# A change to a kernel

A Trainium2 kernel in Tile. Each change is traced through the code before it is run; then its result is given, and at the end why.

## The inputs

From the reference program:

~~~python
D_MODEL = 1024
BATCH = 1
SEQ = 1024
DEPTH = 1
N_META = 16
BLOCK = 128
N_PAD = BLOCK - N_META
SB_HEADS = 8
SB_HEAD_DIM = 64
SB_WIDTH = SB_HEADS * SB_HEAD_DIM
SSM_HEADS = 16
SSM_HEAD_DIM = 64
SSM_WIDTH = SSM_HEADS * SSM_HEAD_DIM
SSM_GROUPS = 2
SSM_STATE = 128
CONV_K = 4
CONV_CH = SSM_WIDTH + 2 * SSM_GROUPS * SSM_STATE
MLA_HEADS = 8
Q_LORA = 384
KV_LORA = 256
QK_NOPE = 64
QK_ROPE = 32
V_HEAD = 64
MLA_WIDTH = MLA_HEADS * V_HEAD
ROPE_BASE = 10000.0
MIX_WIDTH = SB_WIDTH + SSM_WIDTH + MLA_WIDTH
D_FF = -(-8 * D_MODEL // (3 * 256)) * 256
IN_SPLITS = (SB_WIDTH, SB_WIDTH, SB_WIDTH, SSM_WIDTH, CONV_CH, SSM_HEADS, Q_LORA, KV_LORA, QK_ROPE)
IN_DIM = 3 * SB_WIDTH + SSM_WIDTH + CONV_CH + SSM_HEADS + Q_LORA + KV_LORA + QK_ROPE
EPS = 1e-6
kernel_name = "hymba_sb_ssd_mla_hybrid"
F32 = jnp.float32
_drawn_inputs = setup_inputs
def setup_inputs(seed: int = 0) -> dict:
    key = jax.random.key(seed)
    ks = jax.random.split(key, 24)
    def dense(k, shape, fan_in):
        return jax.random.normal(k, shape, F32) * fan_in ** -0.5
    def gain(k, shape):
        return 1.0 + 0.02 * jax.random.normal(k, shape, F32)
    dt0 = jnp.exp(jax.random.uniform(ks[6], (DEPTH, SSM_HEADS), F32, math.log(1e-3), math.log(1e-1)))
    return {
        "x": jax.random.normal(ks[0], (BATCH, SEQ, D_MODEL), F32),
        "meta_tokens": jax.random.normal(ks[1], (N_META, D_MODEL), F32),
        "mix_norm_g": gain(ks[2], (DEPTH, D_MODEL)),
        "w_in": dense(ks[3], (DEPTH, D_MODEL, IN_DIM), D_MODEL),
        "conv_w": dense(ks[4], (DEPTH, CONV_K, CONV_CH), CONV_K),
        "conv_b": 0.02 * jax.random.normal(ks[5], (DEPTH, CONV_CH), F32),
        "dt_bias": dt0 + jnp.log(-jnp.expm1(-dt0)),
        "a_log": jnp.log(jax.random.uniform(ks[7], (DEPTH, SSM_HEADS), F32, 1.0, 16.0)),
        "d_skip": gain(ks[8], (DEPTH, SSM_HEADS)),
        "ssm_norm_g": gain(ks[9], (DEPTH, SSM_WIDTH)),
        "q_norm_g": gain(ks[10], (DEPTH, Q_LORA)),
        "w_uq": dense(ks[11], (DEPTH, Q_LORA, MLA_HEADS * (QK_NOPE + QK_ROPE)), Q_LORA),
        "kv_norm_g": gain(ks[12], (DEPTH, KV_LORA)),
        "w_ukv": dense(ks[13], (DEPTH, KV_LORA, MLA_HEADS * (QK_NOPE + V_HEAD)), KV_LORA),
        "w_out": dense(ks[14], (DEPTH, MIX_WIDTH, D_MODEL), MIX_WIDTH),
        "ffn_norm_g": gain(ks[15], (DEPTH, D_MODEL)),
        "w_gate": dense(ks[16], (DEPTH, D_MODEL, D_FF), D_MODEL),
        "w_up": dense(ks[17], (DEPTH, D_MODEL, D_FF), D_MODEL),
        "w_down": dense(ks[18], (DEPTH, D_FF, D_MODEL), D_FF),
        "final_norm_g": gain(ks[19], (D_MODEL,)),
    }
def setup_inputs(seed=0):
    import zlib
    import numpy as np
    out = dict(_drawn_inputs(seed))
    spreads = {}
    factors = {'mix_norm_g': 2.806,
     'conv_b': 3.101,
     'd_skip': 64.0,
     'ssm_norm_g': 15.896,
     'q_norm_g': 8.0,
     'kv_norm_g': 8.0,
     'ffn_norm_g': 4.675,
     'final_norm_g': 8.068}
    for name, (base, spread) in spreads.items():
        noise = np.random.default_rng([zlib.crc32(name.encode()), seed]).standard_normal(out[name].shape)
        drawn = base * np.exp(spread * noise) if base else spread * noise
        out[name] = __import__('jax').numpy.asarray(drawn.astype(out[name].dtype))
    for name, factor in factors.items():
        out[name] = (out[name] * factor).astype(out[name].dtype)
    return out
~~~

## The kernel

This version passes the check below. Parts that the changes do not touch are left out, as marked.

~~~python
import math
from contextlib import ExitStack
import numpy as np
import concourse.bass as bass
import concourse.tile as tile
from concourse import mybir
from concourse.masks import make_identity
from concourse._compat import with_exitstack
F32 = mybir.dt.float32
F32R = mybir.dt.float32r
BF16 = mybir.dt.bfloat16
AF = mybir.ActivationFunctionType
ALU = mybir.AluOpType
AX = mybir.AxisListType
PSUM = bass.MemoryType.PSUM
DRAM = bass.MemoryType.DRAM
D = 1024
KT = D // 128
SEQ = 1024
META = 16
T = SEQ + META
NQ = SEQ // 128
SB_HEADS = 8
MLA_HEADS = 8
SSM_HEADS = 16
CONV_CH = 1536
NCONV = CONV_CH // 128
Q_LORA = 384
KV_LORA = 256
D_FF = 2816
NF = D_FF // 128
NPLAIN = 2
EPS = 1e-6
NEG = -1e30
# ... lines 35 to 40 stand in the diff
    if n <= 512:
        return [(0, n)]
    blocks = i + 1
    if n <= 1024 and blocks <= 7:
        first = (blocks + 1) // 2 if blocks < 7 else 3
        a = 16 + 128 * first
        return [(0, a), (a, n - a)]
    a = 16 + 128 * 2
    return [(0, a), (a, 384), (a + 384, 384)]
@with_exitstack
def tile_hybrid_block(ctx: ExitStack, tc: tile.TileContext, a: dict):
    nc = tc.nc
    act, dve, pool, pe, sp = nc.scalar, nc.vector, nc.gpsimd, nc.tensor, nc.sync
    PE, DVE, ACT, SP = (getattr(mybir.EngineType, e) for e in ("PE", "DVE", "Activation", "SP"))
    def last_on(engine):
        return next(i for i in reversed(nc.cur_bb.bb.instructions) if i.engine == engine)
    def f32(ap):
        return ap.bitcast(F32)
    dram = ctx.enter_context(tc.tile_pool(name="dram", bufs=1, space=DRAM))
    const = ctx.enter_context(tc.tile_pool(name="const", bufs=1))
    wa = ctx.enter_context(tc.tile_pool(name="wa", bufs=2))
    s_vsb = dram.tile([T + 1, 512], F32, name="s_vsb")
    s_osbh = dram.tile([4, 128, SEQ], F32, name="s_osbh")
    s_osbl = dram.tile([4, 128, SEQ], F32, name="s_osbl")
    s_omla = dram.tile([4, 128, SEQ], F32, name="s_omla")
    s_ossm = dram.tile([8, 128, SEQ], F32, name="s_ossm")
    s_h = dram.tile([8, 128, SEQ], F32, name="s_h")
    s_hops = dram.tile([NF // 2, 8, 128, 512], F32, name="s_hops")
    s_w2 = dram.tile([NF // 2, 128, 512], F32, name="s_w2")
    s_hid = dram.tile([2 * NPLAIN, 128, SEQ], F32, name="s_hid")
    s_y = dram.tile([8, 128, SEQ], F32, name="s_y")
    s_xs = dram.tile([NCONV, 128, T], F32, name="s_xs")
    s_ckv = dram.tile([2, 128, T], F32, name="s_ckv")
    s_cq = dram.tile([3, 128, SEQ], F32, name="s_cq")
    s_kr = dram.tile([64, T], F32, name="s_kr")
    s_krot = dram.tile([32, T], F32, name="s_krot")
    s_kn = dram.tile([4, 128, T], F32, name="s_kn")
    s_qn = dram.tile([4, 128, SEQ], F32, name="s_qn")
    s_qr = dram.tile([2, 128, SEQ], F32, name="s_qr")
# ... lines 80 to 85 stand in the diff
    act.copy(identr, scratch[:, 0:128])
    ident = f32(identr)
    ones = const.tile([128, 128], F32, name="ones")
    dve.memset(ones, 1.0)
    halfcol = const.tile([128, 1], F32, name="halfcol")
    dve.memset(halfcol, 0.5)
    mhalf = const.tile([128, 9], F32, name="mhalf")
    dve.memset(mhalf, -0.5)
    sb_mask = const.tile([128, T], F32, name="sb_mask")
    mla_mask = const.tile([128, 512], F32, name="mla_mask")
    for m, base, fill in ((sb_mask, -1, 1.0), (mla_mask, 0, NEG)):
        pool.memset(m, 0.0)
        last = m[:, m.shape[1] - 128 :]
        pool.affine_select(
            out=last, in_=last, pattern=[[-1, 128]], compare_op=ALU.is_ge, fill=fill,
            base=base, channel_multiplier=1,
        )
    gmix = const.tile([128, KT], F32, name="gmix")
    sp.dma_start(gmix, a["gmix"])
    def load_w(src, cols=1024, wp=None, make=None):
        wp = wp or wa
        raw = wp.tile([128, 1024], F32, tag="wraw", bufs=1, name="wraw")
        sp.dma_start(raw[:, :cols], src)
        hi = make("whi") if make else wp.tile([128, 1024], F32R, tag="whi", name="whi")
        act.copy(hi[:, :cols], raw[:, :cols])
        lo = make("wlo") if make else wp.tile([128, 1024], F32R, tag="wlo", name="wlo")
        pool.tensor_tensor(lo[:, :cols], raw[:, :cols], f32(hi[:, :cols]), op=ALU.subtract)
        return hi, lo
    def dense_fm(dpool, w, nkt, m, mov, chunks, evac):
        hi, lo = w
        for c0, n in chunks:
            ps = dpool.tile([128, 512], F32, tag="d", name="d_ps")
            for kt in range(nkt):
                mh, ml = mov(kt, c0, n)
                wh = hi[:, kt * m : (kt + 1) * m]
                wl = lo[:, kt * m : (kt + 1) * m]
                pe.matmul(ps[:m, :n], wh, mh, start=(kt == 0), stop=False)
                pe.matmul(ps[:m, :n], wl, mh, start=False, stop=False)
                pe.matmul(ps[:m, :n], wh, ml, start=False, stop=(kt == nkt - 1))
            with tc.high_priority(offset=1000):
                evac(ps, c0, n)
    def token_rstd(cols, ps, squares, blocks, width, bufs=1):
        for e, (t0, w) in enumerate(blocks):
            for i, sq in enumerate(squares):
# ... lines 130 to 133 left out
        r = cols.tile([128, nb], F32, tag=f"rc{nb}", bufs=bufs, name="rc")
        e0 = 0
        if blocks[0][1] < 128:
            w = blocks[0][1]
            dve.memset(r[:, 0:1], 1.0)
            dve.tensor_scalar(r[:w, 0:1], ps[:w, 0:1], 1.0 / width, EPS, ALU.mult, ALU.add)
            e0 = 1
        dve.tensor_scalar(r[:, e0:nb], ps[:, e0:nb], 1.0 / width, EPS, ALU.mult, ALU.add)
        pool.tensor_tensor(r, r, mhalf[:, :nb], op=ALU.pow)
        return r
    def spread(row, r, blocks, t0):
        for e, (b0, w) in enumerate(blocks):
# ... lines 146 to 148 left out
    dpool = ctx.enter_context(tc.tile_pool(name="dpsum", bufs=2, space=PSUM))
    tp_st = ExitStack()
    tp = tp_st.enter_context(tc.tile_pool(name="tp", bufs=2, space=PSUM))
    def bank():
        return dpool.tile([128, 512], F32, tag="d", name="d_ps")
    hn_stack = ExitStack()
    ctx_sb = ExitStack()
    keep = hn_stack.enter_context(tc.tile_pool(name="keep", bufs=1))
# ... lines 157 to 159 left out
    fl = hn_stack.enter_context(tc.tile_pool(name="fl", bufs=2))
    def fill_tile(tag, name):
        return fl.tile([128, 388 if tag == "craw" else 384], F32, tag=tag, name=name)
    hnp = hn_stack.enter_context(tc.tile_pool(name="hnp", bufs=1))
# ... lines 164 to 166 left out
    p0 = p0_st.enter_context(tc.tile_pool(name="p0", bufs=1))
    ps0 = p0_st.enter_context(tc.tile_pool(name="ps0", bufs=1, space=PSUM))
    sbq = ctx_sb.enter_context(tc.tile_pool(name="sbq", bufs=4, side="right", reuse_waits="tile"))
    sbv = ctx_sb.enter_context(tc.tile_pool(name="sbv", bufs=2, side="right", reuse_waits="tile"))
    xT = p0.tile([128, KT, T], F32, name="xT")
    raws = [sbq.tile([128, 1024], F32, tag=tag, name="raw") for tag in ("KS", "KS", "K", "K")]
    sqs = [sbq.tile([128, 1024], F32, tag="Q", name="sqs") for _ in range(2)]
    def value_tile(name):
        return sbv.tile([128, 2304], F32R, tag="V", name=name)
    def load_x(i, pairs=range(0, KT, 2)):
        c = slice(CH_ALL[i][0], sum(CH_ALL[i]))
        for k in pairs:
            sp.dma_start(xT[:, k : k + 2, c], a["xT"][k : k + 2, :, c].rearrange("k p t -> p k t"))
    def first_weight(raw, src, hi, lo, engines, first_hi=None):
        m = 1024 // len(engines)
        for j, eng in enumerate(engines):
            c = slice(m * j, m * (j + 1))
            sp.dma_start(raw[:, c], src[:, c])
            if first_hi is dve and j == 0:
                dve.tensor_copy(hi[:, c], raw[:, c])
            else:
                act.copy(hi[:, c], raw[:, c])
            eng.tensor_tensor(lo[:, c], raw[:, c], f32(hi[:, c]), op=ALU.subtract)
        return hi, lo
    def first_operands(i):
        c = slice(CH_ALL[i][0], sum(CH_ALL[i]))
        for k in range(KT):
            g = gmix[:, k : k + 1]
            act.activation(HH[k][:, c], xT[:, k, c], AF.Identity, scale=g)
            dve.scalar_tensor_tensor(HL[k][:, c], xT[:, k, c], g, f32(HH[k][:, c]), ALU.mult, ALU.subtract)
    def chunk_squares(i):
        c0, n = CH_ALL[i]
# ... lines 199 to 204 left out
        for k in range(KT):
            x = xT[:, k, c0 : c0 + n]
            act.activation(squares[k], x, AF.Square)
            if k > 0:
                dve.tensor_tensor(acc, acc, squares[k], op=ALU.add)
        return acc
    def chunk_rstd(i, acc):
# ... lines 212 to 214 left out
        with tc.high_priority(offset=200):
# ... lines 216 to 219 left out
            act.copy(row[:, :n], rrow[:, :n])
        return r, row
    def normalise(i, row):
        c0, n = CH_ALL[i]
        c = slice(c0, c0 + n)
        for k in range(KT):
            hn = xT[:, k, c]
            dve.scalar_tensor_tensor(hn, hn, gmix[:, k : k + 1], row[:, :n], ALU.mult, ALU.mult)
            act.copy(HH[k][:, c], hn)
            (pool if k % 2 else dve).tensor_tensor(HL[k][:, c], hn, f32(HH[k][:, c]), op=ALU.subtract)
# ... lines 230 to 233 left out
    def hn_mov(kt, c0, n):
        return HH[kt][:, c0 : c0 + n], HL[kt][:, c0 : c0 + n]
    def hn_real(kt, c0, n):
        return HH[kt][:, META + c0 : META + c0 + n], HL[kt][:, META + c0 : META + c0 + n]
    def meta_tiles(work):
        tiles = [work.tile([128, 256], F32R, tag=f"pm{e}", bufs=1, name="pm") for e in range(2)]
# ... lines 240 to 242 left out
    def weighted_values(tp, pvp, work, j, rows, V, hh, dram_out, pm, base=None):
# ... lines 244 to 252 left out
        def split(pt, n):
            nb = 4 if work is not sbb else 2
            ph = work.tile([128, 512], F32R, tag="ph", bufs=nb, name="ph")
            pl = work.tile([128, 512], F32R, tag="pl", bufs=nb, name="pl")
            act.copy(ph[:, :n], pt[:, :n])
            dve.tensor_tensor(pl[:, :n], pt[:, :n], f32(ph[:, :n]), op=ALU.subtract)
            return ph, pl
        pt = tp.tile([128, 512], F32, tag="tp", name="ptm")
        pe.transpose(pt[:META, 0:128], pe_odd[:, 0:META], ident)
# ... lines 262 to 265 left out
        for g in range(j + 1):
            last = g == j
            pt = tp.tile([128, 512], F32, tag="tp", name="ptg")
            for e in range(2):
                k0 = META + 128 * (2 * g + e)
# ... lines 271 to 277 left out
        half = work.tile([64, 256], F32, tag="half", bufs=1, name="half")
# ... lines 279 to 315 left out
    def load_values(work, src, p, stage):
        cols = slice(128 * p, 128 * (p + 1))
        V = values_tile(work)
        for b0, parts in value_parts():
            raw = stage.tile([128, 5, 2, 64], F32, tag="vst", bufs=1, name="vst")
            for rows, bs in parts:
                dst = slice(b0 + bs.start, b0 + bs.stop)
# ... lines 323 to 327 left out
    def load_value_steps(work, stage, p):
        cols = slice(128 * p, 128 * (p + 1))
        V = values_tile(work)
        last = work.tile([128, 2, NQ], F32, tag="vlast", name="vlast")
        for half in (slice(0, 64), slice(64, 128)):
            for h in range(2):
                c0 = 128 * p + 64 * h
                src = s_vsb[META + 128 :: 128, c0 : c0 + 64].rearrange("b d -> d b")
                sp.dma_start(last[half, h], src)
        for b0, parts in value_parts():
            raw = stage.tile([128, 5, 2, 64], F32, tag="vst", bufs=1, name="vst")
            prev = stage.tile([128, 5, 2, 64], F32, tag="vsp", bufs=1, name="vsp")
            for rows, bs in parts:
                t0, _ = BLOCKS[b0 + bs.start]
                nb, n = bs.stop - bs.start, rows.stop - rows.start
                for dst, r0 in ((raw, 1 + t0), (prev, t0)):
                    src = s_vsb[r0 : r0 + nb * n, cols].rearrange("(b p) (h d) -> p b h d", p=n, h=2)
# ... lines 345 to 373 left out
        act.activation(d1, d1, AF.Exp, scale=-1.0)
# ... lines 375 to 389 left out
    def running_sums(d1):
# ... lines 391 to 403 left out
        for i, (t0, n) in enumerate(CH_ALL):
# ... lines 405 to 411 left out
            src = acs[:, n - 128 * nb : n].rearrange("h (b t) -> h b t", b=nb)
            sp.dma_start(s_sum[3 * i + 3 - nb : 3 * i + 3].rearrange("b h t -> h b t"), src)
    def conv_unit(u):
        lead = 4
        def evac(ps, t0, m):
# ... lines 417 to 422 left out
            for k in range(3):
                back = 3 - k
                skip = max(0, back - (c0 - t0))
# ... lines 426 to 510 left out
        def k_evac(ps, c0, n, row=None):
# ... lines 512 to 518 left out
        def q_evac(ps, c0, n, row=None):
# ... lines 520 to 527 left out
        return [wa.tile([128, 1024], F32R, tag=tag, name=name) for tag in ("whi", "wlo")]
# ... lines 529 to 533 left out
    first = chunk_squares(0)
# ... lines 535 to 553 left out
        c0, n = CH_ALL[i]
# ... lines 555 to 582 left out
    with ctx_sb as st:
        sbb = st.enter_context(tc.tile_pool(name="sbb", bufs=2, side="right", reuse_waits="tile"))
        sc = st.enter_context(tc.tile_pool(name="sc1", bufs=3, space=PSUM, reuse_waits="tile"))
        pvp = st.enter_context(tc.tile_pool(name="pv1", bufs=1, space=PSUM, reuse_waits="tile"))
# ... lines 587 to 624 left out
    def spread_row(row, r, blocks, chunks, scale=1.0):
        for c0, m in chunks:
# ... lines 627 to 632 left out
    ga = ctx.enter_context(tc.tile_pool(name="ga", bufs=1, side="right", reuse_waits="tile"))
    grow = ga.tile([128, T], F32, name="grow")
    with ExitStack() as st:
        la = st.enter_context(tc.tile_pool(name="la", bufs=1, side="right", reuse_waits="tile"))
        p2_st = ExitStack()
        p2 = p2_st.enter_context(tc.tile_pool(name="p2", bufs=2, side="right", reuse_waits="tile"))
        yps = st.enter_context(tc.tile_pool(name="yps", bufs=4, space=PSUM, reuse_waits="tile"))
# ... lines 640 to 644 left out
        def ssd_chunk(c):
# ... lines 646 to 651 left out
            X = p2.tile([128, D], F32, tag="X", name="X")
# ... lines 653 to 668 left out
            for g in range(2):
# ... lines 670 to 673 left out
                L = p2.tile([128, 8, 128], F32, tag="L", name="L")
# ... lines 675 to 688 left out
                if c > 0:
# ... lines 690 to 696 left out
                    def place(h):
                        return yd[64 * (h % 2) : 64 * (h % 2) + 64, 128 * (h // 2) : 128 * (h // 2 + 1)]
                if c < 8:
# ... lines 700 to 704 left out
                    else:
# ... lines 706 to 708 left out
                        dve.tensor_tensor(S[g], S[g], sps, op=ALU.add)
                if c > 0:
                    for h0 in range(0, 8, 2):
                        for h in (h0, h0 + 1):
                            pe.matmul(place(h), old[:, 64 * h : 64 * (h + 1)], ea[:, h, :], start=True, stop=False)
                        for h in (h0, h0 + 1):
                            hh = 8 * g + h
                            pe.matmul(place(h), X[:, hh * 64 : (hh + 1) * 64], L[:, h, :], start=False, stop=True)
                    for j in range(4):
                        x = xs[:, 4 * g + j]
                        dve.scalar_tensor_tensor(
                            x, x, dsk[:, 4 * g + j : 4 * g + j + 1], yd[:, 128 * j : 128 * (j + 1)], ALU.mult, ALU.add
# ... lines 721 to 734 left out
        def latent(src, nt, n, gain, r, blocks, chunks, scale=1.0):
            H, L = [], []
            for u in range(nt):
                raw = row_tile("lraw")
                sp.dma_start(raw[:, :n], src[u])
                hi = la.tile([128, T], F32R, tag="lat", bufs=6, name="lhi")
                lo = la.tile([128, T], F32R, tag="lat", bufs=6, name="llo")
                act.activation(hi[:, :n], raw[:, :n], AF.Copy, scale=gain[:, u : u + 1])
                dve.scalar_tensor_tensor(
                    lo[:, :n], raw[:, :n], gain[:, u : u + 1], f32(hi[:, :n]), ALU.mult, ALU.subtract
                )
                H.append(hi)
                L.append(lo)
            row = la.tile([128, T], F32, tag="lrow", bufs=1, name="lrow")
            spread_row(row, r, blocks, chunks, scale)
            return (lambda kt, c0, m: (H[kt][:, c0 : c0 + m], L[kt][:, c0 : c0 + m])), row
        def scaled_unit(w, nkt, mov, chunks, n, row, dst):
# ... lines 752 to 755 left out
            sp.dma_start(dst, t[:, :n])
# ... lines 757 to 761 left out
        dve.tensor_tensor(kx[0:32], kx[0:32], ky[0:32], op=ALU.add)
        sp.dma_start(s_krot, kx[0:32])
        ck_mov, ck_row = latent(s_ckv, 2, T, gkv, ck_r, BLOCKS, CH_ALL)
        wv = load_w(a["w_v"])
        for b, (t0, w) in enumerate(BLOCKS):
            ps = bank()
            for kt in range(2):
                ch, cl = ck_mov(kt, t0, w)
                ws = slice(512 * kt, 512 * kt + 512)
                pe.matmul(ps[:w], ch, wv[0][:, ws], start=(kt == 0), stop=False)
                pe.matmul(ps[:w], cl, wv[0][:, ws], start=False, stop=False)
                pe.matmul(ps[:w], ch, wv[1][:, ws], start=False, stop=(kt == 1))
            t = row_tile("vtok")
            act.activation(t[:w, :512], ps[:w], AF.Copy, scale=ck_r[:w, b : b + 1])
            act.dma_start(s_v[b, :w], t[:w, :512])
        wk = load_w(a["w_ukv"])
        for p in range(4):
            scaled_unit([x[:, 256 * p : 256 * (p + 1)] for x in wk], 2, ck_mov, CH_ALL, T, ck_row, s_kn[p])
        cq_mov, cq_row = latent(s_cq, 3, SEQ, gq, cq_r, real, CH_REAL, 1.0 / math.sqrt(96.0))
        ct, sn = row_tile("ct"), row_tile("sn")
        sp.dma_start(ct[:, :SEQ], a["q_cos"])
        sp.dma_start(sn[:, :SEQ], a["q_sin"])
        for t in (ct, sn):
            pool.tensor_tensor(t[:, :SEQ], t[:, :SEQ], cq_row[:, :SEQ], op=ALU.mult)
        for p in range(4):
            if p % 2 == 0:
                wq = load_w(a["w_uq"][p // 2], 768)
            scaled_unit([x[:, 384 * (p % 2) : 384 * (p % 2 + 1)] for x in wq], 3, cq_mov, CH_REAL, SEQ, cq_row, s_qn[p])
        wq = load_w(a["w_uq"][2], 768)
        w1, w2 = ([x[:, 384 * e : 384 * (e + 1)] for x in wq] for e in range(2))
        rot = [row_tile("rot") for _ in range(2)]
        for c0, n in CH_SHORT:
            c = slice(c0, c0 + n)
            banks = []
            dense_fm(dpool, w1, 3, 128, cq_mov, [(c0, n)], lambda ps, *_: banks.append(ps))
            dense_fm(dpool, w2, 3, 128, cq_mov, [(c0, n)], lambda ps, *_: banks.append(ps))
            for half, (op, ta, tb) in enumerate(((ALU.subtract, ct, sn), (ALU.add, sn, ct))):
                t = fill_tile("cacc", "rope")
                dve.tensor_tensor(rot[half][:, c], banks[0][:, :n], ta[:, c], op=ALU.mult)
                dve.tensor_tensor(t[:, :n], banks[1][:, :n], tb[:, c], op=ALU.mult)
                dve.tensor_tensor(rot[half][:, c], rot[half][:, c], t[:, :n], op=op)
        for half in range(2):
            sp.dma_start(s_qr[half], rot[half][:, :SEQ])
    def h_tile(name, dt=F32):
        return hp.tile([128, SEQ], dt, tag="h", name=name)
    def hid_tile(name, dt=F32R):
        return hid.tile([128, SEQ], dt, tag="hid", name=name)
    def h_tile(name, dt=F32):
        return hp.tile([128, SEQ], dt, tag="h", name=name)
    with ExitStack() as st:
        ml = st.enter_context(tc.tile_pool(name="ml", bufs=2, side="right", reuse_waits="tile"))
        mr = st.enter_context(tc.tile_pool(name="mr", bufs=2, side="right", reuse_waits="tile"))
        sc = st.enter_context(tc.tile_pool(name="sc4", bufs=3, space=PSUM, reuse_waits="tile"))
        pvp = st.enter_context(tc.tile_pool(name="pv4", bufs=1, space=PSUM, reuse_waits="tile"))
        def mla_load(h):
            p, hr = h // 2, slice(64 * (h % 2), 64 * (h % 2) + 64)
            out = []
            for cols, parts in (
                (SEQ, [(s_qn[p, hr], 0, 64), (s_qr[0, 16 * h : 16 * h + 16], 64, 80), (s_qr[1, 16 * h : 16 * h + 16], 80, 96)]),
                (T, [(s_kn[p, hr], 0, 64), (s_krot, 64, 96)]),
            ):
                raw = ml.tile([128, T], F32, tag="st", name="st")
                for src, r0, r1 in parts:
                    sp.dma_start(raw[r0:r1, :cols], src)
                hi = ml.tile([128, T], F32R, tag=f"hi{cols}", name="mhi")
                lo = ml.tile([128, T], F32R, tag=f"lo{cols}", name="mlo")
                for c in (slice(0, 512), slice(512, cols)):
                    act.copy(hi[:96, c], raw[:96, c])
                    pool.tensor_tensor(lo[:96, c], raw[:96, c], f32(hi[:96, c]), op=ALU.subtract)
                out += [hi, lo]
            return out
        def mla_row(proj, i, total):
            QH, QL, KH, KL = proj
            n_all = META + 128 * (i + 1)
# ... lines 836 to 841 left out
            banks = []
            for x, (c0, n) in enumerate(chunks):
# ... lines 844 to 848 left out
                if last:
                    dve.tensor_tensor_reduce(
                        ps[:, :n], ps[:, :n], mla_mask[:, 512 - n :], -1.0, sm[:, 0:1] if nch == 2 else -NEG,
                        ALU.add, ALU.min, sm[:, x : x + 1],
                    )
                else:
                    dve.tensor_reduce(sm[:, x : x + 1], ps[:, :n], AX.X, ALU.max, negate=True)
                banks.append((ps, c0, n))
            bias = sm[:, nch - 1 : nch]
            if nch > 2:
                bias = sm[:, 3:4]
                dve.tensor_reduce(bias, sm[:, 0:nch], AX.X, ALU.min)
            for x, (ps, c0, n) in enumerate(banks):
                acc = total if nch == 1 else sm[:, 4 + x : 5 + x]
                sign = -1.0 if x == nch - 1 else 1.0
                act.activation(pr[:, c0 : c0 + n], ps[:, :n], AF.Exp, scale=sign, bias=bias, accum_out=acc)
            if nch > 1:
                dve.tensor_reduce(total, sm[:, 4 : 4 + nch], AX.X, ALU.add)
            return pr
        def mla_head(c):
            nonlocal V
            p, h = c // 2, c % 2
            if h == 0:
                V = load_values(mr, s_v, p, ml)
            proj = mla_load(c)
            inv = mr.tile([128, NQ], F32, tag="inv", bufs=2, name="inv")
            for j in range(NQ // 2):
                rows = [mla_row(proj, i, inv[:, i : i + 1]) for i in (2 * j, 2 * j + 1)]
                weighted_values(tp, pvp, mr, j, rows, V, h, s_omla[p, 64 * h : 64 * (h + 1)], pms[j % 2])
                if j == 1 and c == MLA_HEADS - 1:
                    inverse_sums(c, inv, 0, NQ // 2)
            inverse_sums(c, inv, NQ // 2 if c == MLA_HEADS - 1 else 0, NQ)
        def inverse_sums(c, inv, i0, i1):
            n = i1 - i0
            pt = tp.tile([128, 512], F32, tag="tp", name="invt")
            pe.transpose(pt[:n, 0:128], inv[:, i0:i1], ident)
# ... lines 885 to 894 stand in the diff
        h_st = ExitStack()
        hp = h_st.enter_context(tc.tile_pool(name="hp", bufs=8, reuse_waits="tile"))
        gssm = ga.tile([128, KT], F32, name="gssm")
# ... lines 898 to 927 stand in the diff
            for f in range(KT):
                if f % nf == 0:
                    w = load_w(weights[f // nf])
# ... lines 931 to 939 stand in the diff
    def ffn_bank():
        return pp.tile([128, 512], F32, tag="b", name="b_ps")
    def split(hi, lo, value, eng):
        act.copy(hi, value)
        eng.tensor_tensor(lo, value, f32(hi), op=ALU.subtract)
    def sub(out, x, y):
        dve.tensor_tensor(out, x, y, op=ALU.subtract)
    def add(out, x, y, eng=None):
        (eng or dve).tensor_tensor(out, x, y, op=ALU.add)
    UH, UL = {}, {}
    cols = ctx.enter_context(tc.tile_pool(name="cols", bufs=1, side="right", reuse_waits="tile"))
    gffn = cols.tile([128, KT], F32, name="gffn")
    sp.dma_start(gffn, a["ffn_g"])
    gfin = cols.tile([128, KT], F32, name="gfin")
    sp.dma_start(gfin, a["fin_g"])
    hid = ctx.enter_context(tc.tile_pool(name="hid", bufs=9, side="right", reuse_waits="tile"))
    hic = ctx.enter_context(tc.tile_pool(name="hic", bufs=1, side="right", reuse_waits="tile"))
    hib = ctx.enter_context(tc.tile_pool(name="hib", bufs=2, side="right", reuse_waits="tile"))
    tq = ctx.enter_context(tc.tile_pool(name="tq", bufs=10, side="right", reuse_waits="tile"))
    ub_st = ExitStack()
    ub = ub_st.enter_context(tc.tile_pool(name="ub", bufs=5, side="right", reuse_waits="tile"))
    ue = ub_st.enter_context(tc.tile_pool(name="ue", bufs=2, side="right", reuse_waits="tile"))
    uc = ub_st.enter_context(tc.tile_pool(name="uc", bufs=1, side="right", reuse_waits="tile"))
    def q_tile(name):
        return tq.tile([128, 512], F32, tag="q", name=name)
    def row_sums(squares):
        blocks = [(128 * b, 128) for b in range(4)]
        r = token_rstd(cols, bank(), squares, blocks, D, bufs=2)
        return r, blocks
    def row_spread(r, blocks):
        ps = bank()
        spread(ps, r, blocks, 0)
        return ps
    def normed(k, c):
        u = hT[k][:, HALF[c]]
# ... lines 975 to 977 left out
    def hid_tile(name, dt=F32R):
        nonlocal nhid
        pl, bufs = {1: (hic, 1), 2: (hib, 2), 3: (hib, 2)}.get(nhid % 12, (hid, 9))
        nhid += 1
        return pl.tile([128, SEQ], dt, tag="hid", bufs=bufs, name=name)
    def raw_tile(pl, src=None, dt=F32):
        t = pl.tile([128, 1024], dt, tag="raw", bufs={"ub": 5, "ue": 2, "uc": 1}.get(pl.name, 8), name="raw")
        if src is not None:
            sp.dma_start(t, src)
        return t
    def banks4():
        return [ffn_bank(), ffn_bank(), ffn_bank(), bank()]
    def gather(banks, o0, s):
        for o in range(4):
            add(hT[o0 + o][:, s], hT[o0 + o][:, s], banks[o])
    def operand():
        t = hid_tile("op")
        return t[:, HALF[0]], t[:, HALF[1]]
    def u_late(nm, i, value, eng, make):
        t = make(nm, F32R)
        split(t[:, HALF[0]], t[:, HALF[1]], value, eng)
        UH.setdefault(nm, []).append(t[:, HALF[0]])
        UL.setdefault(nm, []).append(t[:, HALF[1]])
    t = [hid_tile("rows") for _ in range(6)]
    rows, inv = [], grow[:, :SEQ]
    homes = [(raw_tile(ue, dt=F32R), raw_tile(ue, dt=F32R)), (t[0], t[1]), (t[4], t[5]), (t[2], t[3])]
    for kt in range(4):
        hi, lo = homes[kt]
        raw = xr_raw() if kt < 3 else None
        for s in HALF if kt == 3 else (slice(0, SEQ),):
            x = raw if kt < 3 else q_tile("rraw")
            sp.dma_start(x, s_omla[kt, :, s])
            for half in range(2):
                sp.dma_start(inv[64 * half : 64 * half + 64, s], s_inv[2 * kt + half, s].partition_broadcast(64))
            eng = pool if kt < 3 else dve
            eng.tensor_tensor(x, x, inv[:, s], op=ALU.mult)
            split(hi[:, s], lo[:, s], x, eng)
        rows.append((hi, lo))
    xr_st.close()
    ws = [load_w(a["w_o1"][3][g], make=hid_tile if g % 2 else None) for g in range(4)]
    loaded = last_on(SP)
    f1_st = ExitStack()
    f1a = f1_st.enter_context(tc.tile_pool(name="f1a", bufs=1, reuse_waits="tile"))
    f1x = f1_st.enter_context(tc.tile_pool(name="f1x", bufs=6, reuse_waits="tile"))
    def f1_tile(pl, tag, bufs, cols=512, dt=F32):
        return pl.tile([128, cols], dt, tag=tag, bufs=bufs, name=tag)
    def load_first(src):
        hi, lo = load_w(src[0])
        return {i + 1: (hi[:, s], lo[:, s]) for i, s in enumerate(HALF)}
    class GateUp:
# ... lines 1028 to 1031 left out
        def load_early(self):
            for src in (a["w_gate"], a["w_up"]):
                raw = wa.tile([128, 1024], F32, tag="wraw", bufs=1, name="wraw")
                sp.dma_start(raw, src[2 * self.p])
                w = {}
                for i in (1, 2):
                    w[i] = f1_tile(f1x, "wh", 6, dt=F32R), f1_tile(f1x, "wl", 6, dt=F32R)
                    split(*w[i], raw[:, HALF[i - 1]], pool)
                self.w.append(w)
        def load(self, first=True):
            for j, src in enumerate((a["w_gate"], a["w_up"])):
                raw = [f1_tile(f1a, "raw", 4, 1024) for _ in range(2)]
                for e in range(2):
                    sp.dma_start(raw[e], src[2 * self.p + e])
                self.raw.append([raw[i][:, s] for i in range(2) for s in HALF])
                if not first:
                    self.w.append({})
                if len(self.w) == 2 or not first:
                    continue
                hi = wa.tile([128, 1024], F32R, tag="whi", name="whi")
                lo = wa.tile([128, 1024], F32R, tag="wlo", name="wlo")
                split(hi, lo, raw[0], pool)
                self.w.append({1: (hi[:, HALF[0]], lo[:, HALF[0]]), 2: (hi[:, HALF[1]], lo[:, HALF[1]])})
        def sums(self):
            if self.p == 0:
                self.s2 = [q_tile("s2") for _ in range(2)]
            else:
                both = wa.tile([128, 1024], F32, tag="wraw", bufs=1, name="s2")
                self.s2 = [both[:, s] for s in HALF]
            for s2, (a11, a12, a21, a22) in zip(self.s2, self.raw):
                sub(a21, a11, a21)
                sub(s2, a22, a21)
                add(a11, s2, a11)
                sub(a12, a12, s2)
        def split_sums(self, which=(6, 5, 7, 3, 4)):
            for i in which:
                for j in range(2):
                    a11, a12, a21, a22 = self.raw[j]
                    hi, lo = f1_tile(f1x, "wh", 6, dt=F32R), f1_tile(f1x, "wl", 6, dt=F32R)
                    split(hi, lo, {6: self.s2[j], 5: a11, 7: a21, 3: a12, 4: a22}[i], (dve, pool)[i in (6, 7, 4) or self.p == 0 and i == 5])
                    self.w[j][i] = hi, lo
        def product(self, i, u, bank, start, stop, part=slice(0, 8)):
            if i in self.before:
                self.before.pop(i)()
            banks, skip = bank, not start
            for j, k in [(j, k) for j in range(2) for k in range(4)][part]:
                hi, lo = self.w[j][i]
                ks = slice(128 * k, 128 * (k + 1))
                pe.matmul(banks[j], hi[:, ks], UH[u][k], start=start and k == 0, stop=False, skip_group_check=skip)
                pe.matmul(banks[j], lo[:, ks], UH[u][k], start=False, stop=False, skip_group_check=skip)
                pe.matmul(banks[j], hi[:, ks], UL[u][k], start=False, stop=stop and k == 3, skip_group_check=skip)
# ... lines 1083 to 1094 left out
        def hid_sums(self, q):
# ... lines 1096 to 1100 left out
            if q == 1:
                into(h[1], h[3], h[1], ALU.subtract)
                self.store(7, h[1])
                into(h[0], h[1], h[0], ALU.add)
                self.store(6, h[0])
                into(h[3], h[3], h[0], ALU.subtract)
                self.store(5, h[3])
            if q == 2:
                into(h[2], h[2], h[0], ALU.subtract)
# ... lines 1110 to 1113 left out
        def top_first(self):
            A = self.A = [ffn_bank() for _ in range(2)]
# ... lines 1116 to 1120 left out
        def top_second(self, part=slice(0, 8)):
# ... lines 1122 to 1150 left out
    NP = NF // 2
# ... lines 1152 to 1157 left out
    def last_rows(f, c):
        ps = (bank, ffn_bank)[c]()
        wh, wl = (x[:, 512 * (f % 2) : 512 * (f % 2 + 1)] for x in ws[f // 2])
        s = HALF[c]
        for kt, (hi, lo) in enumerate(rows):
            ks = slice(128 * kt, 128 * (kt + 1))
# ... lines 1164 to 1166 left out
        with tc.high_priority(offset=1000):
# ... lines 1168 to 1184 left out
    with tc.high_priority(offset=400):
# ... lines 1186 to 1191 left out
    for nm, u, k0 in (("B11", u11, 0), ("B21", u21, 4)):
# ... lines 1193 to 1204 left out
    with tc.high_priority(offset=100):
# ... lines 1206 to 1213 left out
        for w, src in zip(unit.w, (a["w_gate"], a["w_up"])):
            w.update(load_first(src))
    unit.top_first()
    with tc.high_priority(offset=400):
# ... lines 1218 to 1229 left out
    with tc.high_priority(offset=1000):
# ... lines 1231 to 1257 left out
    unit.before = {3: before3, 7: before7, 4: before4}
    unit.rest()
    for p in range(1, NP):
# ... lines 1261 to 1266 left out
        if p == NP - 1:
            ub_st.close()
            fr = ctx.enter_context(tc.tile_pool(name="fr", bufs=1, side="right", reuse_waits="tile"))
# ... lines 1270 to 1272 left out
    fo = ctx.enter_context(tc.tile_pool(name="fo", bufs=1, reuse_waits="tile"))
    f2 = ctx.enter_context(tc.tile_pool(name="f2", bufs=1, reuse_waits="tile"))
# ... lines 1275 to 1280 left out
    def operand():
        nonlocal nop
        t = fo.tile([128, 1024], F32R, tag="op", bufs=4, name="op") if nop % 16 >= 12 else hid_tile("op")
        nop += 1
        return t
    hT = [f2.tile([128, SEQ], F32, name=f"hF{k}") for k in range(KT)]
    both = wa.tile([128, 1024], F32, tag="wraw", bufs=1, name="E1")
    E1 = [t[:, s] for t in (grow, both) for s in HALF]
    pending = []
    def operands(i, p):
        raw = next_raw()
        left = raw[:, HALF[0]]
        a11, a21, a12, a22 = (a["w_down"][2 * p + e][:, s] for e in range(2) for s in HALF)
# ... lines 1294 to 1311 left out
            hi, lo = (wa.tile([128, 1024], F32R, tag=f"w{x}", name=f"w{x}") for x in ("hi", "lo"))
# ... lines 1313 to 1318 left out
    def product(i, banks, start):
        for p in range(NPLAIN, NP):
            hi, lo = operands(i, p)
            hh, hl = hi[:, HALF[1]], lo[:, HALF[1]]
            for o in range(4):
                os = slice(128 * o, 128 * (o + 1))
                first, last = start and p == NPLAIN, p == NP - 1
# ... lines 1326 to 1328 left out
    lo, hi = HALF
# ... lines 1330 to 1354 left out
    for f in range(2 * NPLAIN):
        parts = []
        for src in (a["w_down"][f], s_hid[f]):
# ... lines 1358 to 1363 left out
    def down(o, t0, n):
# ... lines 1365 to 1367 left out
        ps = ffn_bank()[:, :n]
        for e, (w, h) in enumerate(last):
            wh, wl = (x[:, os] for x in w[o // 4])
# ... lines 1371 to 1401 left out
        with tc.high_priority(offset=1000):
# ... lines 1403 to 1412 left out
        with tc.high_priority(offset=100):
# ... lines 1414 to 1421 left out
                t = f2.tile([128, 1024], F32, tag="raw", bufs=8, name="outt")[:, : ng * n].rearrange("p (o t) -> p o t", o=ng)
# ... lines 1423 to 1429 left out
    rstds = wa.tile([128, 1024], F32, tag="wraw", bufs=1, name="rstds")
    r0, _ = last_part(0, 512)
# ... lines 1432 to 1510 left out
~~~

## The check

Each version is built for the chip and then run in the instruction-level simulator with its race detector on. The run must end, and the outputs must be finite and agree with the reference within bounds. A version can fail by a data race, a semaphore race, a deadlock, NaN or inf, wrong values, a read of memory that it has not written, or a refusal by the build. The simulator fills memory that was never written with NaN and refuses most reads of bytes that still belong to an earlier tile. Tile gives a tile its slot at its first write; tiles of one tag take their slots in the order in which the code first writes them, while other ready work may be reordered; a deadlock over slots is found when the kernel is built.

## Change 1, to the kernel above

~~~diff
--- before.py
+++ after.py
@@ -35,6 +35,7 @@
 CH_ALL = [(0, 272), (272, 384), (656, 384)]
 CH_REAL = [(0, 512), (512, 512)]
 CH_SHORT = [(0, 384), (384, 384), (768, 256)]
+HALVES = (slice(0, 512), slice(512, 1024))
 BLOCKS = [(0, META)] + [(META + 128 * b, 128) for b in range(NQ)]
 def key_chunks(i):
     n = 16 + 128 * (i + 1)
@@ -80,6 +81,8 @@
     s_v = dram.tile([9, 128, 512], F32, name="s_v")
     s_sum = dram.tile([9, 16, 128], F32, name="s_sum")
     s_inv = dram.tile([MLA_HEADS, SEQ], F32, name="s_inv")
+    s_wo = dram.tile([4, 2, 128, 1024], F32, name="s_wo")
+    s_to = dram.tile([4, 128, 5, 512], F32, name="s_to")
     scratch = wa.tile([128, 1024], F32, tag="wraw", bufs=1, name="masks")
     make_identity(nc, scratch[:, 0:128])
     identr = const.tile([128, 128], F32R, name="identr")
@@ -885,10 +888,27 @@
             rows = mr.tile([NQ, 128], F32, tag="invr", bufs=1, name="invr")[:n]
             dve.reciprocal(rows, pt[:n, 0:128])
             sp.dma_start(s_inv[c, 128 * i0 : 128 * i1].rearrange("(i p) -> i p", p=128), rows)
+        wsp = hn_stack.enter_context(tc.tile_pool(name="wsp", bufs=4))
+        def weight_sums(quarters, out):
+            a11, a12, a21, a22 = t = [wsp.tile([128, 512], F32, tag="ws", name="ws") for _ in range(4)]
+            for dst, src in zip(t, quarters):
+                sp.dma_start(dst, src)
+            for i, (x, y, op, z) in enumerate(
+                ((a11, a21, ALU.subtract, a21), (a22, a21, ALU.subtract, a22), (a22, a11, ALU.add, a11), (a12, a22, ALU.subtract, a12))
+            ):
+                pool.tensor_tensor(z, x, y, op=op)
+                sp.dma_start(out[i], z)
+        def out_weight_sums(n):
+            op, cols = n // 2, HALVES[n % 2]
+            g1, g2 = a["w_o1"][1], a["w_o1"][2]
+            quarters = [w[:, cols] for w in (g1[op], g2[op], g1[2 + op], g2[2 + op])]
+            weight_sums(quarters, [s_wo[i, op, :, cols] for i in range(4)])
         V = None
         pms = meta_tiles(mr)
         for c in range(MLA_HEADS):
             mla_head(c)
+            if 1 <= c <= 4:
+                out_weight_sums(c - 1)
         gate_r = gate_units()
         spread_row(grow, gate_r, real, CH_REAL)
         hn_stack.close()
@@ -898,30 +918,19 @@
         sp.dma_start(gssm, a["ssm_g"])
         hT = [h_tile(f"hT{k}") for k in range(KT)]
         xr_st = ExitStack()
-        xr = xr_st.enter_context(tc.tile_pool(name="xr", bufs=10, reuse_waits="tile"))
+        xr = xr_st.enter_context(tc.tile_pool(name="xr", bufs=12, reuse_waits="tile"))
         def xr_tile(dt=F32R):
             return xr.tile([128, 1024], dt, tag="raw", name="raw")
         def xr_raw():
             return xr.tile([128, 1024], F32, tag="tmp", bufs=2, name="xraw")
         def out_rows(src, k0, nk, weights):
-            H, L = [], []
-            for kt in range(k0, k0 + nk):
-                hi, lo = xr_tile(), xr_tile()
-                if src is s_ossm:
-                    raw = xr_raw()
-                    sp.dma_start(raw, src[kt])
-                    dve.tensor_tensor(raw, raw, grow[:, :SEQ], op=ALU.mult)
-                    act.activation(hi, raw, AF.Copy, scale=gssm[:, kt : kt + 1])
-                    dve.scalar_tensor_tensor(lo, raw, gssm[:, kt : kt + 1], f32(hi), ALU.mult, ALU.subtract)
-                H.append(hi)
-                L.append(lo)
-            if src is not s_ossm:
-                for c0, n in CH_REAL:
-                    for e in range(nk):
-                        for dst, part in zip((H[e], L[e]), src):
-                            sp.dma_start(f32(dst[:, c0 : c0 + n]), part[k0 + e, :, c0 : c0 + n])
-                for k in range(KT):
-                    sp.dma_start(hT[k], a["xT"][k, :, META:])
+            H, L = [xr_tile() for _ in range(nk)], [xr_tile() for _ in range(nk)]
+            for c0, n in CH_REAL:
+                for e in range(nk):
+                    for dst, part in zip((H[e], L[e]), src):
+                        sp.dma_start(f32(dst[:, c0 : c0 + n]), part[k0 + e, :, c0 : c0 + n])
+            for k in range(KT):
+                sp.dma_start(hT[k], a["xT"][k, :, META:])
             def mov(kt, c0, n):
                 return H[kt][:, c0 : c0 + n], L[kt][:, c0 : c0 + n]
             nf = KT // nk
@@ -931,9 +940,69 @@
                 def evac(ps, c0, n):
                     dve.tensor_tensor(hT[f][:, c0 : c0 + n], hT[f][:, c0 : c0 + n], ps, op=ALU.add)
                 dense_fm(dpool, [x[:, 128 * nk * (f % nf) :] for x in w], nk, 128, mov, CH_REAL, evac)
+        def state_operands():
+            lo, hi = HALVES
+            X = {i: [[xr_tile(), xr_tile()] for _ in range(2)] for i in (1, 2)}
+            for k in range(4):
+                x, y = xr_raw(), xr_raw()
+                z = sb_mask[:, HALVES[k % 2]]
+                for t, kt, i in ((x, k, 1), (y, 4 + k, 2)):
+                    sp.dma_start(t, s_ossm[kt])
+                    dve.scalar_tensor_tensor(t, t, gssm[:, kt : kt + 1], grow[:, :SEQ], ALU.mult, ALU.mult)
+                    h, l = (d[:, HALVES[k % 2]] for d in X[i][k // 2])
+                    act.copy(h, t[:, lo])
+                    dve.tensor_tensor(l, t[:, lo], f32(h), op=ALU.subtract)
+                for out, p, q in ((z, x[:, hi], x[:, lo]), (x[:, lo], y[:, hi], x[:, hi]), (x[:, hi], y[:, hi], z), (y[:, lo], y[:, lo], x[:, hi])):
+                    pool.tensor_tensor(out, p, q, op=ALU.subtract)
+                act.dma_start(s_to[k, :, 0], z)
+                act.dma_start(s_to[k, :, 1:3], y.rearrange("p (o c) -> p o c", o=2))
+                act.dma_start(s_to[k, :, 3:5], x.rearrange("p (o c) -> p o c", o=2))
+            return X
+        def state_rows():
+            X = state_operands()
+            place = {5: 0, 4: 1, 3: 2, 7: 3, 6: 4}
+            g1, g2 = a["w_o1"][1], a["w_o1"][2]
+            def operand(i, parts=range(2)):
+                X.setdefault(i, [])
+                for e in parts:
+                    raw, h, l = xr_raw(), xr_tile(), xr_tile()
+                    src = s_to[2 * e : 2 * e + 2, :, place[i]].rearrange("k p c -> p k c")
+                    sp.dma_start(raw.rearrange("p (k c) -> p k c", k=2), src)
+                    act.copy(h, raw)
+                    (dve, pool)[e].tensor_tensor(l, raw, f32(h), op=ALU.subtract)
+                    X[i].append((h, l))
+            def step(op, banks, i, start, out):
+                src = {1: g1[op], 2: g2[op], 4: g2[2 + op], 7: s_wo[0, op], 6: s_wo[1, op], 5: s_wo[2, op], 3: s_wo[3, op]}
+                wh, wl = load_w(src[i])
+                for e, ps in enumerate(banks):
+                    for k in range(4):
+                        ks = slice(512 * e + 128 * k, 512 * e + 128 * (k + 1))
+                        h, l = (t[:, HALVES[k % 2]] for t in X[i][k // 2])
+                        first, skip = start and k == 0, not start
+                        pe.matmul(ps, wh[:, ks], h, start=first, stop=False, skip_group_check=skip)
+                        pe.matmul(ps, wl[:, ks], h, start=False, stop=False, skip_group_check=skip)
+                        pe.matmul(ps, wh[:, ks], l, start=False, stop=k == 3, skip_group_check=skip)
+                    with tc.high_priority(offset=1000):
+                        for half, c in out:
+                            t = hT[4 * half + 2 * op + e][:, HALVES[c]]
+                            dve.tensor_tensor(t, t, ps, op=ALU.add)
+            operand(6)
+            for n, turn in enumerate(
+                (
+                    ((1, ((0, 1), (1, 0), (1, 1))), (2, ((0, 0),))),
+                    ((6, ((1, 0),)), (5, ((1, 1),)), (3, ((0, 1),))),
+                    ((7, ((1, 1),)), (4, ((1, 0),))),
+                )
+            ):
+                if n > 0:
+                    for i in ((5, 3), (7, 4))[n - 1]:
+                        operand(i)
+                for op in range(2):
+                    banks = [bank(), bank()]
+                    for j, (i, out) in enumerate(turn):
+                        step(op, banks, i, j == 0, out)
         out_rows((s_osbh, s_osbl), 0, 4, a["w_o1"][0])
-        out_rows(s_ossm, 0, 4, a["w_o1"][1])
-        out_rows(s_ossm, 4, 4, a["w_o1"][2])
+        state_rows()
     tp_st.close()
     pp = ctx.enter_context(tc.tile_pool(name="pp", bufs=6, space=PSUM, reuse_waits="tile"))
     HALF = (slice(0, 512), slice(512, 1024))
~~~

### Trace

1. The diff in order:
 - `HALVES` is a module constant, two 512-column slices.
 - `s_wo` [4,2,128,1024] and `s_to` [4,128,5,512] are new DRAM tiles.
 - `wsp` (SBUF, left side, on `hn_stack`, 4 slots of 2 KiB, tag `ws`), `weight_sums` and `out_weight_sums` are new, called after heads 1 to 4.
 - `xr` tag `raw` goes from 10 to 12 slots of 4 KiB; tag `tmp` keeps 2.
 - `out_rows` loses its `s_ossm` branch and keeps the tuple branch.
 - `state_operands` and `state_rows` replace two `out_rows` calls. They touch `s_ossm`, `sb_mask`, `s_to`, `s_wo`, `xr`, `wa`, the two `d` banks and `hT`.

2. Weight side. `quarters` is (g1[op], g2[op], g1[2+op], g2[2+op]). Old `out_rows` took feature f from `weights[f // 2]` at column `512 * (f % 2)`, with g1 holding k 0..3 and g2 holding k 4..7. So a11 and a12 are output half 0, a21 and a22 output half 1. The sums in turn:
 - out[0] = a11-a21
 - out[1] = a22-(a11-a21) = a21+a22-a11
 - out[2] = out[1]+a11 = a21+a22
 - out[3] = a12-out[1]

 Each in-place target is overwritten only after its last needed read: a21 is next used as its new value, and a11 is replaced third and not read fourth. `src` maps 7, 6, 5, 3 to s_wo[0..3]. n=0..3 gives (op, column half) = (0,0),(0,1),(1,0),(1,1), so all of `s_wo` is written before `load_w` reads it.

3. `wsp` slots. Four tiles per call fill four slots. Call 2's loads need call 1's stores and GpSimd ops, all earlier in code order, and call 1 needs nothing from call 2. a12 is stored last and the load that takes its slot waits for that. Can SP stall for ever? Each wait points backwards, so no cycle forms. GpSimd operands are all SBUF fp32, and no PSUM is touched.

4. State side, k=0. x is `s_ossm[0]`, y is `s_ossm[4]`, each multiplied by gssm and `grow`. With b11=x lo, b12=x hi, b21=y lo, b22=y hi:
 - z = b12-b11
 - x lo = b22-b12
 - x hi = b22-z = b22-b12+b11
 - y lo = b21-(x hi)

 X[1] and X[2] took b11 and b21 from `t[:, lo]` before the in-place writes. Those overwrites come later in code on another engine, so Tile adds the WAR wait. Stored slots: 0=z, 1=y lo, 2=b22, 3=b22-b12, 4=x hi. `place` is {5:0, 4:1, 3:2, 7:3, 6:4}, which matches. For k=1 z uses the other half of `sb_mask`; for k=2 the first half again, after the ACT-queue store of k=0, a tracked dependency.

5. Does the product recombine? Name the products P1..P7, with P4 = a22(b21-T2), the negative of the usual term.
 - Turn 0: P1 is added to (0,1),(1,0),(1,1), then P1+P2 to (0,0).
 - Turn 1: P6 to (1,0), P6+P5 to (1,1), P6+P5+P3 to (0,1).
 - Turn 2: P7 to (1,1), P7+P4 to (1,0).

 Totals: C11=P1+P2, C12=P1+P6+P5+P3, C21=P1+P6+P7+P4, C22=P1+P6+P5+P7. Expanding C12: P5+P6+P1 carry (a21+a22)(b12-b11), (a21+a22-a11)T2 and a11b11, and P3 carries (a12-a21-a22+a11)b22. With T2 = b22-b12+b11 the sum reduces to a11b12+a12b22. The identity holds for the other quadrants too, with the P4 sign matching `y lo - x hi`. `hT[4 * half + 2 * op + e]` covers features 0..7.

6. Operand layout. `operand(i)` loads s_to[2e:2e+2] as (k c), so even k is in the first 512 columns and odd k in the second. `step` reads `HALVES[k % 2]` of `X[i][k // 2]`. In `state_operands`, `X[i][k // 2]` is filled with the same rule. DRAM source [128,2,512] and SBUF view [128,2,512] agree, with partitions in dim 0. The DRAM read depends on stores of k=2e and 2e+1, written before `operand(6)`.

7. PSUM. `banks = [bank(), bank()]` uses both `d` slots. The first group has start at k=0 with `skip_group_check` False and stops at k=3. Later groups have start=False, skip True. The PSUM page of the Trainium skill says `last_mm` leaves the bits set, and that a synchronised read of a partial sum is allowed. So P2 accumulates onto P1 after the adds have read it. The next `banks` starts in the same slots only after their last evacuation. Could matmul and DVE collide in a bank? The addition and the next matmul share `ps`, so Tile serializes them. No other tile is in that bank.

8. `xr` slots. `out_rows` takes 8 of 12. X[1] and X[2] first write 4 tiles at k=0 (slots free) and 4 at k=2, after the first `out_rows` tiles are released by matmuls earlier in the code. `operand(6)` takes 4, giving 4+4+4=12 live in turn 0. Before turn 1, operands 5 and 3 need 8 slots, released by X[1] and X[2], whose last reads are turn 0's matmuls, traced before. Then 6, 5, 3 fill 12. Turn 2 needs 8 for 7 and 4, released by turn 1. Ten slots would have failed, twelve close exactly.

9. `tmp` slots. x and y of k=1 wait for the ACT stores of k=0, which wait for GpSimd ops of k=0 alone. In `operand`, raw e=0 and e=1 are released by the ACT copy and the DVE or GpSimd subtraction. `load_w` needs `wraw`, one `whi` and one `wlo`, released by earlier steps. No forward wait appears.

10. Is `sb_mask` still needed? It is the stick-breaking mask; `mla_row` prints `mla_mask`. No printed later line reads `sb_mask`, and the `ctx_sb` phase lies before. `gssm` is loaded by `sp.dma_start(gssm, ...)`, `grow` by `spread_row`, both before use. No line still passes `s_ossm` to `out_rows`, so the removed branch leaves no caller.

11. Space. `xr` grows by 8192 B, `wsp` adds 8192 B in another period. While `xr` lives beside the FFN pools, printed left tiles: const about 7360, `wa` 20480, `hp` 32768, `xr` 57344, together 117952 B. Right: `hid`/`hic`/`hib` 49152, `tq` 20480, `ub`/`ue`/`uc` 32768, `ga` and `cols` about 4256, together 106656. The sum is 224608 B. The old sum, 216416, already exceeds 208 KiB (212992), so the build's limit in this kernel is not that figure. The active size is 229376 B, which leaves at most 4768 B for unprinted tiles. In the MLA period the `pr` buffer count is not printed, so that total cannot be formed. The question stays open, with no printed overflow of the physical size.

12. Operands and precision. The F32R tiles of `state_operands` and `state_rows` are written by `act.copy` or by subtraction, as rounded hi and lo. `act.dma_start` and `sp.dma_start` move fp32 to fp32 without a cast. The added subtractions are fp32 and each product keeps three hi/lo terms, so the extra error is a few fp32 roundings on terms of ordinary size.

13. Weighing. Algebra, indices, slots and bank order close. The riskiest new access is the slot reuse of `xr` by operands 5 and 3, closed by `bufs=12` and by turn 0's matmuls standing before them in code. The remaining doubt is space, a build refusal. The forecast is that the version passes.

Verdict before the run: it passes the check (chance of passing: 80 in 100).

### Result

The version passed the check. It also gave the right result on a Trainium2 chip.

## Why change 1 passed

A near version deadlocked:

~~~text
DeadlockException: Deadlock detected!
Tile raw_11478 (needed by I-11481, InstTensorTensor from kernel.py::973) is waiting for a slot of tag 'raw' (without tag= or offset=, a tile's tag is its name) of pool 'xr' (bufs=11); all of that tag's slots are held by raw_11307, raw_11308, raw_11453, raw_11454, raw_11459, raw_11460, raw_11465, raw_11466, raw_11471, raw_11472, raw_11477.
Tile xraw_11690 (needed by I-11693, InstDMACopy from kernel.py::971) is waiting for a slot of tag 'tmp' of pool 'xr' (bufs=3); all of that tag's slots are held by xraw_11476, xraw_11678, xraw_11684.
[cut]
~~~

From that version to this one (the hunks that bear on the fault; one other is left out):

~~~diff
--- before.py
+++ after.py
@@ -919,9 +919,9 @@
         hT = [h_tile(f"hT{k}") for k in range(KT)]
         xr_st = ExitStack()
-        xr = xr_st.enter_context(tc.tile_pool(name="xr", bufs=11, reuse_waits="tile"))
+        xr = xr_st.enter_context(tc.tile_pool(name="xr", bufs=12, reuse_waits="tile"))
         def xr_tile(dt=F32R):
             return xr.tile([128, 1024], dt, tag="raw", name="raw")
         def xr_raw():
-            return xr.tile([128, 1024], F32, tag="tmp", bufs=3, name="xraw")
+            return xr.tile([128, 1024], F32, tag="tmp", bufs=2, name="xraw")
         def out_rows(src, k0, nk, weights):
             H, L = [xr_tile() for _ in range(nk)], [xr_tile() for _ in range(nk)]
@@ -945,5 +945,6 @@
             X = {i: [[xr_tile(), xr_tile()] for _ in range(2)] for i in (1, 2)}
             for k in range(4):
-                x, y, z = (xr_raw() for _ in range(3))
+                x, y = xr_raw(), xr_raw()
+                z = sb_mask[:, HALVES[k % 2]]
                 for t, kt, i in ((x, k, 1), (y, 4 + k, 2)):
                     sp.dma_start(t, s_ossm[kt])
@@ -988,5 +987,5 @@
                             t = hT[4 * half + 2 * op + e][:, HALVES[c]]
                             dve.tensor_tensor(t, t, ps, op=ALU.add)
-            operand(6, (0,))
+            operand(6)
             for n, turn in enumerate(
                 (
@@ -996,6 +995,4 @@
                 )
             ):
-                if n == 1:
-                    operand(6, (1,))
                 if n > 0:
                     for i in ((5, 3), (7, 4))[n - 1]:
~~~

The tightest point is the `raw` tag of `xr`. Turn 1 runs products 6, 5 and 3. Each operand is two `h`, `l` pairs, so 3 × 4 = 12 tiles are live together: `for op in range(2)` replays all three, and the op 0 step of product 3 precedes the op 1 step of product 6. The line that keeps it right is `tile_pool(name="xr", bufs=12`. The moved `z = sb_mask[:, HALVES[k % 2]]` lets `tmp` drop from 3 to 2, so both versions hold 14 slots.

The near version had `bufs=11`. Its split `operand(6, (0,))`, with `operand(6, (1,))` at `n == 1`, cut turn 0 to 8 + 2 = 10 tiles but left turn 1 at 12. The message lists 11 holders and waiter `raw_11478`, whose place fits the last `l`, that of operand 3, part 1; `raw_11307` and `raw_11308` are likely the first part of operand 6. Those are released only after op 1's product 6, which PE reaches after op 0's product 3, which needs `raw_11478`. The `tmp` wait of `xraw_11690` likely follows, since `xraw_11476` is held for the blocked subtraction.

The rule that a tile waits for a free slot of its tag comes from the message; the count of 12 comes from the code.

The trace in hindsight. The forecast was right. Step 8 decided it: it counts 4+4+4=12 in turn 0, 12 again for 6, 5 and 3, and closes turn 2 through turn 1's releases. The near run confirms the turn 1 count, since 11 slots deadlock. The pass settles step 11's open space doubt for this build: its printed sum of 224608 B recounts correctly and the unprinted tiles fitted. The exact limit stays unknown. Steps 10 and 11 lean partly on left-out lines, for other readers of `sb_mask` and for the `pr` buffer count. The algebra of steps 2, 4 and 5 recounts correctly, and the chip's right result agrees with it.

To carry over. When operands are kept across several products and replayed in a second loop over the same bank set, count the live tiles of the tag for every turn, not only the first, and compare the largest count with `bufs`. Deferring one operand's load helps only the turn before it.
